# A change to a kernel

A Trainium2 kernel in raw Bass. Each change is traced through the code before it is run; then its result is given, and at the end why.

## The inputs

From the reference program:

~~~python
D_MODEL = 1024
BATCH = 1
SEQ = 256
DEPTH = 2
CHUNK = 64
Q_BLOCK = 128
N_A_LAYERS = DEPTH // 2
N_B_LAYERS = DEPTH - N_A_LAYERS
RWKV_HEAD = 64
RWKV_HEADS = D_MODEL // RWKV_HEAD
DECAY_LORA = 64
ICLR_LORA = 64
GATE_LORA = 160
LNX_EPS = 64e-5
MLA_HEADS = 16
QK_NOPE = 64
QK_ROPE = 32
V_HEAD = 64
Q_LORA = 384
KV_LORA = 256
ROPE_THETA = 10000.0
NEG_INF = -1e30
D_FF = 2816
CONV_W = 3
NORM_EPS = 1e-6
ROPE_THETA_2 = 500000.0
ROPE_FRACTION = 4
N_MIXERS = 2
DIFF_HEAD_DIM = 64
DIFF_HEADS = D_MODEL // (2 * DIFF_HEAD_DIM)
DIFF_V_DIM = 2 * DIFF_HEAD_DIM
DSA_HEAD_DIM = 64
DSA_HEADS = D_MODEL // DSA_HEAD_DIM
DSA_Q_RANK = D_MODEL // 4
IDX_HEADS = 8
IDX_DIM = 64
TOPK_MAX = 256
D_FF_2 = 4 * D_MODEL
N_DIFF_LAYERS = (DEPTH + 1) // 2
N_DSA_LAYERS = DEPTH // 2
_drawn_inputs = setup_inputs
def setup_inputs(seed=0):
    out = dict(first_inputs(seed))
    for name, value in second_inputs(seed + 1).items():
        if name != "x":
            out[name + "_2"] = value
    return out
def setup_inputs(seed=0):
    import zlib
    import numpy as np
    out = dict(_drawn_inputs(seed))
    spreads = {}
    factors = {'ffn_conv_b': 4.873,
     'a_w1': 6.473,
     'a_w2': 6.807,
     'norm_mix_2': 4.338,
     'norm_mlp_2': 3.507,
     'diff_q_norm_2': 8.0,
     'diff_k_norm_2': 8.0,
     'diff_lam_q1_2': 4.913,
     'diff_lam_k1_2': 8.0,
     'diff_subln_2': 5.899,
     'dsa_cq_norm_2': 7.153,
     'dsa_q_norm_2': 8.0,
     'dsa_k_norm_2': 8.0}
    for name, (base, spread) in spreads.items():
        noise = np.random.default_rng([zlib.crc32(name.encode()), seed]).standard_normal(out[name].shape)
        drawn = base * np.exp(spread * noise) if base else spread * noise
        out[name] = __import__('jax').numpy.asarray(drawn.astype(out[name].dtype))
    for name, factor in factors.items():
        out[name] = (out[name] * factor).astype(out[name].dtype)
    return out
~~~

## The kernel

This version passes the check below. Parts that the changes do not touch are left out, as marked.

~~~python
from contextlib import ExitStack
import math
import numpy as np
import concourse.bass as bass
from concourse import mybir
F32 = mybir.dt.float32
F32R = mybir.dt.float32r
I32 = mybir.dt.int32
ALU = mybir.AluOpType
ACT = mybir.ActivationFunctionType
AX_X = mybir.AxisListType.X
P = 128
# ... lines 13 to 15 left out
KT = D // P
# ... lines 17 to 37 left out
E05 = math.exp(-0.5)
LAM_INIT = 0.8 - 0.6 * math.exp(-0.3 * 0)
COLS = [("g0_mix", 8), ("g0_ffn", 8), ("g1_mix", 8), ("g_kv", 8), ("g1_ffn", 8), ("n0_mix", 8),
        ("n0_mlp", 8), ("n1_mix", 8), ("n1_mlp", 8), ("mu", 48), ("w0", 8), ("a0", 8), ("k_k", 8),
# ... lines 42 to 45 left out
CONSTS = [("ident", 128), ("eps", 2), ("blk16", 64), ("sel", 142), ("unit16", 16), ("amask", 384),
# ... lines 47 to 50 left out
CH = 64
NCK = T // CH
def offsets(table):
    at, out = 0, {}
# ... lines 55 to 58 left out
def program(nc, d, out_d):
    COL, NCOL = offsets(COLS)
    ROW, NROW = offsets(ROWS)
    CON, NCON = offsets(CONSTS)
    ctx = ExitStack()
    with ctx:
# ... lines 65 to 70 left out
        def over(name, base, at, shape, dt=F32R):
# ... lines 72 to 74 left out
        ps = ctx.enter_context(nc.psum_tensor("ps", [P, 8, 512], F32))
# ... lines 76 to 83 left out
        rows = sb("rows", [P, NROW])
        con = sb("con", [P, NCON])
# ... lines 86 to 105 left out
        def row(name):
            a, n = ROW[name]
            return rows[:, a:a + n]
        def cst(name):
            a, n = CON[name]
            return con[:, a:a + n]
        ident = cst("ident")
# ... lines 113 to 155 left out
        job_rdy = sem("job_rdy")
# ... lines 157 to 160 left out
        x_done = sem("x_done")
        f1_rdy = sem("f1_rdy")
        gc_rdy = sem("gc_rdy")
        ge_rdy = sem("ge_rdy")
        h_rdy = sem("h_rdy")
        hs_rdy = sem("hs_rdy")
        gate_rdy = sem("gate_rdy")
        half_rdy = sem("half_rdy")
        lo_rdy = sem("lo_rdy")
        xs_rdy = sem("xs_rdy")
        wk = {n: sem("wk_" + n) for n in
# ... lines 172 to 178 stand in the diff
               "k2d", "nab", "clean",
               "nsn", "neven", "nblk",
               "nrep", "nev", "nsol", "ex",
               "bt", "btc",
               "mm", "cpv", "cpa",
               "mean", "cen", "sqr", "rstd", "yn",
               "g", "gx", "cv", "bv"]}
        pool_c = sem("pool_c")
        qz_rdy = sem("qz_rdy")
        rs_rdy = sem("rs_rdy")
        uq_in = sem("uq_in")
# ... lines 190 to 262 left out
        JOBS = [("k", 4), ("lora", 2), ("wz", 4), ("r", 4), ("v", 2), ("bonus", 1),
                ("v2", 2), ("bk", 4), ("kvu", 8), ("qu", 8),
                ("qt1", 4), ("din", 8), ("din2", 4), ("sin", 4), ("uqx", 2),
                ("uqq", 4), ("sin2", 6), ("k3", 4)]
        J, NJ = offsets(JOBS)
# ... lines 268 to 270 left out
        def bank(j):
            return 4 + j % 4
# ... lines 273 to 289 left out
        def jobs_use(name, per_slot):
            def put(a0, n, j0):
                for s in range(n):
                    a_last[a0 + s] = (job_rdy, j0 + per_slot * (s + 1))
# ... lines 294 to 296 left out
        jobs_use("w_v", 2)(a_at["w_v"] + 1, 1, J["v2"][0])
# ... lines 298 to 303 left out
        for w, n in [("wo0", 2), ("ffn0", 11), ("wo1", 2), ("ffn1", 11), ("din", 6), ("wo2", 2),
                     ("mlp0", 8), ("sin", 5), ("wo3", 2), ("mlp1", 8)]:
            for c in range(n):
# ... lines 307 to 313 left out
                if w in ("din", "sin"):
                    a_free.append((job_rdy, in_job(w, c) + 2))
# ... lines 316 to 326 left out
        def a_half(w, slot, half):
            if w.startswith("ffn"):
                return ringA[:, slot, :].rearrange("p (k j n) -> p k j n", k=KT, j=2)[
                    :, :, :, half * P:(half + 1) * P]
            return ringA[:, slot, :].rearrange("p (k n) -> p k n", k=KT)[
# ... lines 332 to 345 left out
        AR = ARf.rearrange("p (k c j t) -> p k c j t", k=KT, c=NCK, j=2)
        ARg = ARf.rearrange("p (g j t) -> p g j t", g=KT * NCK, j=2)
# ... lines 348 to 350 left out
        bon = c(32)
# ... lines 352 to 355 left out
        lm = dl[:, T:T + KT * NCK]
# ... lines 357 to 361 left out
        kwl = [over("kwl0", "arena", 6144, [P, 2048]), over("kwl1", "rows", 1024, [P, 2048])]
# ... lines 363 to 365 left out
        def k_unit(s):
            if s < 2:
                return by_k(ringA[:, 1, 2048 * s:2048 * s + 2048])
            return by_k(vtok if s == 2 else rows[:, 3072:5120])
        vxh, vxl = over("vxh", "xn", 0, [P, KT, T]), over("vxl", "ringB", 0, [P, KT, T])
        vwh = [over("vwh%d" % i, base, at, [P, 2048])
               for i, (base, at) in enumerate((("arena", 12288), ("rows", 1024),
                                               ("ringB", 4096), ("ringB", 6144)))]
        def v_half(ap, i):
            return ap[:, (a_at["w_v"] + i // 2) % 2, 2048 * (i % 2):2048 * (i % 2) + 2048]
        btk = R[2].rearrange("p (j c) -> p j c", j=2)
        eN = kT_
        hflat = hT[:, :, :].rearrange("p k t -> p (k t)")
# ... lines 379 to 385 stand in the diff
        nprod, nprod1 = rows[:, 3072:3312], rows[:, 3312:3552]
        COLUMNS = [[15, 14, 3], [13, 12, 7], [11, 10, 9, 2], [8, 6, 5, 4, 1]]
        REP = {}
        for b_, widths in enumerate(COLUMNS):
            o_ = 512 * b_
            for w_ in widths:
                REP[BLK - 1 - w_] = (b_, o_, w_)
                o_ += H * w_
        Sst = [xn[:, 1, 512 * i:512 * i + 512] for i in range(2)]
        k2 = xx
        bT = aT
        ytok = hflat
# ... lines 398 to 412 left out
        def head_rows(i):
            return slice(CH * i, CH * i + CH)
# ... lines 415 to 423 left out
        c.at = 6528
# ... lines 425 to 435 left out
        c.at = 20480
# ... lines 437 to 439 left out
        m_v = rows[:, ROW["lnx_w"][0]:ROW["lnx_w"][0] + 2048].rearrange("p (t n) -> p t n", t=2)
# ... lines 441 to 460 left out
        c.at = 18432
# ... lines 462 to 467 left out
        KT8 = rows[:, 0:2048].rearrange("p (k t) -> p k t", k=8)
# ... lines 469 to 484 left out
        c.at = 16384
# ... lines 486 to 491 left out
        s_sq = rows[:, 2048:6144]
        s_uq = rows[:, 0:3072].rearrange("p (k n) -> p k n", k=2)
        s_uqh, s_uql = over("s_uqh", "rows", 3072, [P, 2, 1536]), over("s_uql", "rows", 0, [P, 2, 1536])
# ... lines 495 to 503 left out
        def fm(ap):
            return ap.rearrange("p (k t) -> p k t", k=KT)
# ... lines 506 to 516 left out
        for c_ in range(NCK):
            u_, more = 2 * c_, c_ < NCK - 1
# ... lines 519 to 545 left out
        def _(sp):
            xd = d["x"].rearrange("(t p) n -> p t n", p=P)
            sp.dma_start(x[:, 0, :], xd[:, 0, :]).then_inc(x_in, 16)
            sp.dma_start(con[:, 0:EARLY], d["con"][:, 0:EARLY]).then_inc(early_in, 16)
# ... lines 550 to 552 left out
            sp.dma_start(con[:, EARLY:], d["con"][:, EARLY:]).then_inc(con_in, 16)
# ... lines 554 to 560 left out
            def ffn_loads(w, gate_up):
                n = INST.index(w)
                a0, g0 = a_at[w], G0[w]
                def load_a(ch, par=None):
                    par = ch if par is None else par
                    ap = (a0 + par) % 2
                    if isinstance(ch, int):
                        s, v = a_last[a0 + ch - 2]
# ... lines 569 to 615 left out
            for dst, src in [(g2a_sb, d["a_g2"][0:P, :]),
                             *[(g2b_sb[32 * c:32 * c + 32, :], d["a_g2"][P:GLORA, :])
                               for c in range(NCK)]]:
                sp.dma_start(dst, src).then_inc(late_in, 16)
            sp.wait_ge(kp["wl"], 4)
            for dst, src in [(spread, d["spread"]),
                             *[(rows[head_rows(i), 4 * D:],
# ... lines 623 to 630 left out
            sp.wait_ge(wk["ex"], NCK)
            sp.dma_start(rows[:, 0:4 * D], d["rows"].to_broadcast([P, 4 * D])
# ... lines 633 to 655 left out
        def _(pe):
# ... lines 657 to 659 left out
            def turn_heads(name, half):
# ... lines 661 to 666 left out
                for t in range(NT):
                    for k in range(4 * half, 4 * half + 4):
                        o = (k % 2) * T + t * P
                        last = nc.tensor.transpose(ps[:, tbank(name, k // 2), o:o + P],
                                                   xn[:, t, k * P:(k + 1) * P], ident)
                        if t == 1 and k % 2:
                            last.then_inc(tp_rdy, 1)
            def turn16(name):
                for t in range(NT):
                    if name in XN:
                        pe.wait_ge(xn_rdy, 2 * XN[name] + t + 1)
                    for k in range(KT):
                        o = (k % 2) * T + t * P
                        dst = ps[:, tbank(name, k // 2), o:o + P]
                        if name in LATE:
# ... lines 682 to 685 left out
                            last = nc.tensor.transpose(dst, x[:, t, k * P:(k + 1) * P], ident)
# ... lines 687 to 692 left out
                        else:
                            last = nc.tensor.transpose(dst, xn[:, t, k * P:(k + 1) * P], ident)
                        if t == 1 and k % 2:
                            last.then_inc(tp_rdy, 1)
            def turn_tokens():
                rdy = 2 * XN["o0"]
                for c in range(NCK):
                    if c == NCK - 1:
                        keep(2, 0)
                    pe.wait_ge(*((wk["gx"], 1), (xn_rdy, rdy + 1), (wk["gx"], 2), (xn_rdy, rdy + 2))[c])
                    for p in range(KT):
                        o = (p % 2) * T + c * CH
                        for i in range(2):
                            r = head_rows(i)
                            last = mm(ps[r, tbank("o0", p // 2), o:o + CH],
                                      xnflat[r, c * 512 + p * CH:c * 512 + p * CH + CH],
                                      ident[r, CH * i:CH * i + CH], start=True, stop=True)
                        if c == NCK - 1 and p % 2:
                            last.then_inc(tp_rdy, 1)
            def warm(n):
                for _ in range(n):
                    mm(ps[:, 7, 0:P], ident, ident, start=True, stop=True)
            def keep(n, b):
                for _ in range(n):
                    mm(ps[:, b, 0:T], ident, con[:, 0:T], start=True, stop=True)
# ... lines 718 to 720 left out
            def job_bank(j):
                if j >= 4:
                    pe.wait_ge(job_out, j - 3)
                return bank(j)
            def token_jobs(a, j0, src, kts, chunks):
# ... lines 726 to 728 left out
                for n in chunks:
                    for t in range(NT):
                        b = job_bank(j)
# ... lines 732 to 735 left out
                        last.then_inc(job_rdy, 1)
# ... lines 737 to 797 left out
            def split_jobs(a, j0, name=None, between=None, inside=None):
                banks = (0, 1) if name else (job_bank(j0), job_bank(j0 + 1))
                split_slot(a, banks, name, job_rdy, between, inside)
# ... lines 801 to 906 left out
                chunk_walk(pe, w, step)
                if nf == 2:
                    second(NCH[w] - 1, 1, last_one=True)
            def feature_job(a0, j0, s, xi):
                a, j = a0 + s // 2, j0 + s
                if s % 2 == 0:
                    wait_a(a)
                b = job_bank(j)
                for q in range(2):
                    for k in range(KT):
                        o = k * 512 + (2 * (s % 2) + q) * P
# ... lines 918 to 931 stand in the diff
                        pe.wait_ge(vp["xl" if n else "xh"], 1)
                    for k in range(KT):
                        i = 2 * slot + k // 4
# ... lines 935 to 949 stand in the diff
                pe.wait_ge(wk["azo"], 1)
                for k in range(KT):
                    a0 = CON["sel"][0] + 14 - 2 * k
                    for j in range(4):
                        o = k * T + j * CH
                        last = mm(ps[32 * j:32 * j + 32, 0, 0:CH], con[:, a0:a0 + 32],
                                  xnflat[:, o:o + CH], start=(k == 0), stop=(k == KT - 1))
                last.then_inc(wk["ksum"], 1)
            def key_factors():
                pe.wait_ge(late_in, 16 * 8)
                pe.wait_ge(wk["kinv"], 1)
                pe.wait_ge(wk["azo"], 4)
                for k in range(KT):
                    for j in range(4):
                        r = slice(32 * j, 32 * j + 32)
                        last = mm(ps[:, j, k * CH:k * CH + CH], spread[r, k * P:(k + 1) * P],
                                  kinv[r, :], start=True, stop=True)
                last.then_inc(wk["kall"], 1)
            def block_products(half):
# ... lines 969 to 971 left out
                for c in (2 * half, 2 * half + 1):
                    for k in range(KT):
                        for i in range(2):
                            r = head_rows(i)
                            last = mm(ps[r, c, k * CH:k * CH + CH],
                                      fm(bT)[r, k, c * CH:c * CH + CH], AR[r, k, c, 0, :],
# ... lines 978 to 992 left out
            def token_turn(b, src, c):
                for p in range(KT):
                    for i in range(2):
                        r = head_rows(i)
                        last = mm(ps[r, b, p * CH:p * CH + CH], fm(src)[r, p, c * CH:c * CH + CH],
                                  ident[r, CH * i:CH * i + CH], start=True, stop=True)
# ... lines 999 to 1004 left out
            def key_part(s, q, part):
# ... lines 1006 to 1009 left out
                b = job_bank(J["k"][0] + s)
# ... lines 1011 to 1023 left out
            last.then_inc(job_rdy, 1)
            for s in range(1, 4):
# ... lines 1026 to 1028 left out
                last.then_inc(job_rdy, 1)
# ... lines 1030 to 1033 left out
            b = job_bank(j)
            for k in range(KT):
                for i in range(2):
# ... lines 1037 to 1039 left out
                    last = mm(ps[i * LORA:(i + 1) * LORA, b, 0:T], ringA[:, a % 2, o:o + LORA],
                              fm(MIXES[i][1])[:, k, :], start=(k == 0), stop=(k == KT - 1))
            last.then_inc(job_rdy, 1)
            b = job_bank(j + 1)
            xi = fm(MIXES[2][1])
# ... lines 1045 to 1050 left out
            for k in range(KT):
                o = k * wl + 2 * LORA + P
                for c in range(NCK):
                    last = mm(ps[32 * c:32 * c + 32, b, T:T + CH], ringA[:, a % 2, o:o + 32],
                              xi[:, k, c * CH:c * CH + CH], start=(k == 0), stop=(k == KT - 1))
            last.then_inc(job_rdy, 1)
            pe.wait_ge(const_in, 16 * 4)
            pe.wait_ge(job_out, J["lora"][0] + 1)
            for s in range(4):
                b = job_bank(J["wz"][0] + s)
                for q in range(2):
                    k = 2 * s + q
                    for i, (wsb, b2, done) in enumerate(((w2_sb, b, job_rdy), (a2_sb, s, wk["az"]))):
                        last = mm(ps[:, b2, q * T:(q + 1) * T], wsb[:, k * P:(k + 1) * P],
                                  lT[i * LORA:(i + 1) * LORA, 0:T], start=True, stop=True)
                        if q:
                            last.then_inc(done, 1)
            pe.wait_ge(xs_rdy, 10)
            for s in range(4):
                feature_job(a_at["w_r"], J["r"][0], s, fm(MIXES[4][1]))
                if s == 0:
                    key_sums()
                if s == 1:
                    key_factors()
            for half in range(2):
# ... lines 1076 to 1083 stand in the diff
            pe.wait_ge(wk["ops"], 1)
            for src in (bT, k2):
                for c in range(2):
                    token_turn(job_bank(j), src, c).then_inc(job_rdy, 1)
                    j += 1
            pe.wait_ge(wk["nev"], 8)
            for m, src in enumerate((bT, k2)):
                token_turn(2 + m, src, 2).then_inc(wk["bt"], 1)
            def need(u, name):
                pe.wait_ge(*EV_N[u, name])
            def gate_part(c, i, left, right, first):
                return mm(ps[head_rows(i), c, :], left,
# ... lines 1096 to 1101 left out
            def gates_narrow(cs):
                for i in range(2):
                    for c in cs:
                        r = slice(32 * c, 32 * c + 32)
# ... lines 1106 to 1108 left out
            for u, name in ORDER:
# ... lines 1110 to 1141 left out
                for q in range(4):
                    p = 4 * l + q
                    fq = slice(q * CH, q * CH + CH)
                    fp = slice(p * CH, p * CH + CH)
                    j0 = slice(2 * q * CH, 2 * q * CH + CH)
                    j1 = slice(2 * q * CH + CH, 2 * q * CH + 2 * CH)
                    v = chunk(vtok, c)[:, fp]
                    toks = slice(c * CH, c * CH + CH)
                    if name == "nb":
                        for i in range(2):
                            r = head_rows(i)
                            last = mm(ps[r, b, j0], fm(bT)[r, p, toks], AR[r, p, c, 1, :],
                                      start=True, stop=True)
                        for i in range(2):
                            r = head_rows(i)
                            last = mm(ps[r, b, j1], AR[r, p, c, 0, :], fm(bT)[r, p, toks],
                                      start=True, stop=True)
                    elif name == "sk":
                        for i in range(2):
                            r = head_rows(i)
                            last = mm(ps[r, b, 2 * q * CH:2 * q * CH + 2 * CH], fm(k2)[r, p, toks],
                                      AR[r, p, c, :, :].rearrange("p j t -> p (j t)"),
                                      start=True, stop=True)
                    elif name in ("MT", "y0", "h1", "h2", "h3"):
# ... lines 1166 to 1170 left out
                        for i in range(2):
                            r = head_rows(i)
                            last = mm(ps[r, b, fq], left[r], right[r], start=True, stop=True)
                    elif name == "rhs":
                        if c:
                            for i in range(2):
                                r = head_rows(i)
                                mm(ps[r, b, fq], AR[r, p, c, 0, :], S[r, fp], start=True, stop=False)
                        for i in range(2):
                            r = head_rows(i)
                            last = mm(ps[r, b, fq], AK[r, j0], v[r], start=(c == 0), stop=True)
                    elif name == "S":
                        for i in range(2):
                            r = head_rows(i)
                            mm(ps[r, b, fq], btk_at(1, c)[r, fp], v[r], start=True, stop=False)
                        for i in range(2):
                            r = head_rows(i)
                            last = mm(ps[r, b, fq], btk_at(0, c)[r, fp], L["u1"][r, fq],
                                      start=False, stop=True)
                    else:
                        if c:
                            for i in range(2):
                                r = head_rows(i)
                                mm(ps[r, b, fq], AR[r, p, c, 1, :], S[r, fp], start=True, stop=False)
                        for i in range(2):
                            r = head_rows(i)
                            mm(ps[r, b, fq], AK[r, j1], v[r], start=(c == 0), stop=False)
                        for i in range(2):
                            r = head_rows(i)
# ... lines 1200 to 1214 left out
            def small_turn(b0, src, kts, n):
                pe.wait_ge(pre["tsm"], n)
                for k in range(kts):
                    for t in range(NT):
                        o = (k % 2) * T + t * P
                        last = nc.tensor.transpose(ps[:, b0 + k // 2, o:o + P],
                                                   src[:, t, k * P:(k + 1) * P], ident)
# ... lines 1222 to 1244 left out
            def up(j0, w, cols_, hi, lo, wh, wl, n):
                for left, right, rdy in ((hi, wh, None), (lo, wh, dn["tl"]), (hi, wl, dn["lo"])):
                    if rdy is not None:
                        pe.wait_ge(rdy, n[0] if rdy is dn["tl"] else n[1])
                    for j in range(4):
                        if rdy is None:
                            job_bank(j0 + j)
                        t, o = j % 2, cols_[j // 2]
                        for k in range(len(wh)):
                            last = mm(ps[:, bank(j0 + j), 0:w], left[:, k, t * P:(t + 1) * P],
# ... lines 1255 to 1257 left out
                        if right is wl:
                            last.then_inc(job_rdy, 1)
            def heads_turn(s0, n, src, h0):
                for s in range(s0, s0 + n):
                    if 4 <= s < 10:
                        pe.wait_ge(dn["kto"], s - 3)
                    for i in range(4):
                        h, t = h0 + 2 * (s - s0) + i // 2, i % 2
                        last = nc.tensor.transpose(ps[0:QD, turn_at(s), i * P:(i + 1) * P],
                                                   src[:, t, h, :], ident)
                    last.then_inc(dn["kt"], 1)
            def turn_blocks(j0, blocks):
                for jj in range((len(blocks) + 1) // 2):
                    b = job_bank(j0 + jj)
                    for i in range(2 * jj, min(2 * jj + 2, len(blocks))):
                        src, w = blocks[i]
                        for t in range(NT):
                            o = (i % 2) * T + t * P
                            last = nc.tensor.transpose(ps[0:w, b, o:o + P], src(t), ident)
                    last.then_inc(job_rdy, 1)
            def attend(layer, qt, kt, v, dv, softs, values=None, behind_first=None,
# ... lines 1279 to 1291 left out
                def turn(h):
# ... lines 1293 to 1301 left out
                    for i in range(3):
                        last = nc.tensor.transpose(ps[:, b, i * P:(i + 1) * P],
                                                   pr[:, (per * h) % 4, i * P:(i + 1) * P], ident)
# ... lines 1305 to 1379 left out
            def last_job(b):
                return max(j for j in range(J["din2"][0] + 2) if bank(j) == b)
            def turn_pairs(j, banks):
                for i, b in enumerate(banks):
                    for k in (2 * i, 2 * i + 1):
                        for t in range(NT):
                            o = (k % 2) * T + t * P
                            last = nc.tensor.transpose(ps[:, b, o:o + P],
                                                       d_p[:, j, t, k * P:(k + 1) * P], ident)
                    last.then_inc(pre["dt"], 1)
            def value_part(half, left, right, first=False, last=None):
                a = a_at["din"] + 5
                for t in range(NT):
                    if first and t == 1:
                        pe.wait_ge(job_out, last_job(V5[1]) + 1)
                    for k in range(4 * half, 4 * half + 4):
                        o = (k % 4) * 512
                        ins = mm(ps[:, V5[t], :], left[:, k, t * P:(t + 1) * P],
                                 right[:, half, o:o + 512], start=(first and k == 0),
                                 stop=(last is job_rdy and k == KT - 1))
                    if last is job_rdy:
                        ins.then_inc(job_rdy, 1)
                if last is a_used:
                    ins.then_inc(a_used, 1)
            def values(part):
# ... lines 1405 to 1410 left out
                else:
                    pe.wait_ge(al_rdy, n + 1)
                    value_part(1, hTh, Al, last=job_rdy)
# ... lines 1414 to 1439 left out
            def turn_aside(b0, blocks):
                for i, src in enumerate(blocks):
                    for t in range(NT):
                        o = (i % 2) * T + t * P
                        last = nc.tensor.transpose(ps[:, b0 + i // 2, o:o + P], src(t), ident)
# ... lines 1445 to 1476 left out
            for j, off in ((J["uqx"][0], 1024), (J["uqq"][0], 0), (J["uqq"][0] + 2, 512)):
                for t in range(NT):
                    b = job_bank(j + t)
# ... lines 1480 to 1487 left out
                    last.then_inc(job_rdy, 1)
# ... lines 1489 to 1491 left out
            keep(2, job_bank(J["k3"][0]))
# ... lines 1493 to 1504 left out
        def _(act):
# ... lines 1506 to 1511 left out
            eps = con[:, CON["eps"][0]:CON["eps"][0] + 1]
            eps_l = con[:, CON["eps"][0] + 1:CON["eps"][0] + 2]
# ... lines 1514 to 1547 left out
            def turned(name, gain, gain2=None):
                n = TI[name]
                for k in range(4, 8):
# ... lines 1551 to 1556 left out
                    else:
                        nc.scalar.copy(hT[:, k, :], src).then_inc(ha_rdy, 1)
# ... lines 1559 to 1585 left out
            def res_norm(mi):
# ... lines 1587 to 1590 left out
                def summed(t, half):
                    o = slice(512 * half, 512 * half + 512)
# ... lines 1593 to 1604 left out
            def job(j, *copies, b=None):
                act.wait_ge(job_rdy, j + 1)
                for f in copies:
                    last = f(ps[:, bank(j) if b is None else b, :])
                last.then_inc(job_out, 1)
            def turned_split(name, gain=None, pairs_=range(4)):
                n = TI[name]
                for b in pairs_:
                    act.wait_ge(tp_rdy, 4 * n + b + 1)
                    if gain is None:
                        last = nc.scalar.copy(hTh[:, 2 * b:2 * b + 2, :].rearrange("p k t -> p (k t)"),
# ... lines 1616 to 1620 left out
            def round_slot(a, half):
# ... lines 1622 to 1625 left out
                nc.scalar.copy(k_half(Ah[:, half, :], a, 0), k_half(ringA[:, a % 2, :], a, half)
                               ).then_inc(ah_rdy, 1)
            def round_a(w, ch, par, half):
                a0, g0 = a_at[w], G0[w]
                ap = (a0 + par) % 2
                act.wait_ge(a_loaded[ap], ch * 16 + (32 * ((a0 + par) // 2 + 1) - 16 * par))
                if not isinstance(ch, int) or ch >= 1:
                    act.wait_ge(f1_rdy, ch * 2 + (2 * g0 + half - 1))
                nc.scalar.copy(a_split(w, Ah, half), a_half(w, ap, half)).then_inc(ah_rdy, 1)
            def round_b(w, ch, par, half):
# ... lines 1636 to 1640 left out
                nc.scalar.copy(Bh[:, half, 0:n], ringB[:, bp, half * n:(half + 1) * n]
# ... lines 1642 to 1645 left out
            def ffn(w, gelu, then=None, norm_name=None):
# ... lines 1647 to 1649 left out
                def step(ch, par):
                    last = isinstance(ch, int) and ch == NCH[w] - 1
                    for half in range(2):
# ... lines 1653 to 1657 left out
                        if not gelu or not (start or end):
# ... lines 1659 to 1662 left out
                            nc.scalar.copy(gup if gelu else hsum, ps[:, b:b + 2, c0:c0 + T]
# ... lines 1664 to 1678 left out
                    if then == "sin" and isinstance(ch, int) and ch == NCH[w] - 2:
                        act.wait_ge(uq_in, 16)
                        for k in range(2):
                            nc.scalar.copy(s_uqh[:, k, :], s_uq[:, k, :]).then_inc(uq["hi"], 1)
# ... lines 1683 to 1697 left out
            def turned_keys(j):
                for s in range(4):
                    job(j + s, lambda p: nc.scalar.copy(
                        KT8[:, 2 * s:2 * s + 2, :].rearrange("p k t -> p (k t)"), p))
            def feature_copies(j, dst, parts):
                for s in parts:
                    o = dst[:, 512 * s:512 * s + 512]
                    job(j + s, lambda p, o=o: nc.scalar.copy(o, p))
            def v_copies(j, half):
                for t in range(NT):
                    o = vtok[:, t * D + half * 512:t * D + half * 512 + 512]
                    job(j + t, lambda p, o=o: nc.scalar.copy(o, p))
            def k_round(s):
                act.wait_ge(k_in[s], 16)
                if s >= 2:
                    act.wait_ge(job_rdy, J["k"][0] + s - 1)
                nc.scalar.copy(by_k(kwh[:, s % 2, :]), k_unit(s)).then_inc(kp["wh"], 1)
# ... lines 1715 to 1719 left out
            for half in range(2):
                k_round(half)
                o = slice(4 * half, 4 * half + 4)
                act.wait_ge(xs_rdy, half + 1)
                nc.scalar.copy(kxh[:, o, :], fm(MIXES[3][1])[:, o, :]).then_inc(kp["xh"], 1)
# ... lines 1725 to 1731 left out
            job(j, lambda p: A_(lT[0:LORA, 0:T], p[0:LORA, 0:T], ACT.Tanh),
                lambda p: nc.scalar.copy(lT[LORA:2 * LORA, 0:T], p[LORA:2 * LORA, 0:T]))
            job(j + 1, lambda p: A_(sigg[:, 0:T], p[:, 0:T], ACT.Sigmoid),
                lambda p: A_(sigg[:, T:T + CH], p[:, T:T + CH], ACT.Sigmoid))
            j = J["wz"][0]
            for s in range(4):
                job(j + s, *[lambda p, q=q: A_(fm(zs)[:, 2 * s + q, :], p[:, q * T:(q + 1) * T],
                                               ACT.Sigmoid, bias=col("w0", 2 * s + q))
                             for q in range(2)])
            for s in range(4):
                act.wait_ge(wk["az"], s + 1)
                for q in range(2):
                    last = A_(fm(aT)[:, 2 * s + q, :], ps[:, s, q * T:(q + 1) * T], ACT.Sigmoid,
                              bias=col("a0", 2 * s + q))
# ... lines 1746 to 1748 left out
            A_(kinv, ps[:, 0, 0:CH], ACT.Sqrt).then_inc(wk["kroot"], 1)
            def r_copy(s):
                job(J["r"][0] + s, lambda p: nc.scalar.copy(rT[:, 512 * s:512 * s + 512], p))
            def v_copy(j, half, t):
                o = 256 * half
                job(j + t, *[lambda p, c2=c2, i=i: nc.scalar.copy(
                    chunk(vtok, 2 * t + c2)[head_rows(i), o:o + 256].rearrange("p (q n) -> p q n", q=4),
                    p[head_rows(c2), :].rearrange("p (q i n) -> p q i n", q=4, i=2)[:, :, i, :])
                    for c2 in range(2) for i in range(2)])
            def v_round(i, free=None, n=1):
# ... lines 1759 to 1762 left out
                nc.scalar.copy(vwh[i][:, :], v_half(ringA, i)).then_inc(vp["wh"], 1)
            def even_blocks(half):
                act.wait_ge(wk["nsn"], half + 1)
                for b in range(4):
                    r = slice(32 * b, 32 * b + 32)
                    o = 32 * (b % 2)
                    last = nc.scalar.copy(
# ... lines 1770 to 1773 left out
            def rows_copy(ch):
                if ch:
                    act.wait_ge(wk["nsol"], ch)
                for b, widths in enumerate(COLUMNS):
                    act.wait_ge(wk["nrep"], 4 * ch + b + 1)
                    n = H * sum(widths)
                    nc.scalar.copy(nrep[:, 512 * b:512 * b + n], ps[:, b, 0:n]
# ... lines 1781 to 1783 left out
            A_(eQ, zs, ACT.Exp).then_inc(wk["exp"], 1)
            r_copy(1)
            act.wait_ge(wk["k2d"], 1)
            A_(eN, Lc, ACT.Exp, scale=-1.0).then_inc(wk["exp"], 1)
            r_copy(2)
            v_round(0, wk["exp"], 1)
            v_round(1)
            act.wait_ge(wk["nab"], 1)
            act.wait_ge(xs_rdy, 12)
            nc.scalar.copy(vxh[:, :, :], fm(MIXES[5][1])).then_inc(vp["xh"], 1)
            r_copy(3)
            for half in range(2):
                even_blocks(half)
            A_(ARg[:, :, 1, :], Lc.rearrange("p (g t) -> p g t", t=CH), ACT.Exp).then_inc(wk["exp"], 1)
            A_(cl, cl, ACT.Exp).then_inc(wk["exp"], 1)
            v_round(2, job_rdy, J["r"][0] + 4)
# ... lines 1800 to 1807 stand in the diff
            j = J["bk"][0]
            for m in range(2):
                for s in range(2):
                    o = btk[:, m, s * 512:(s + 1) * 512]
                    job(j, lambda p, o=o: nc.scalar.copy(o, p))
                    j += 1
            for m in range(2):
                act.wait_ge(wk["bt"], m + 1)
                nc.scalar.copy(btk_at(m, 2), ps[:, 2 + m, :]).then_inc(wk["btc"], 1)
            def gn_square(c):
                act.wait_ge(wk["cen"], c + 1)
                A_(dl, chunk(ytok, c), ACT.Square).then_inc(wk["sqr"], 1)
            def gn_root(c):
                root("lnxc%d" % c, gs_[:, 32 + 8 * c:40 + 8 * c], gs_[:, 8 * c:8 * c + 8], HD, eps_l)
            for u, name in ORDER:
# ... lines 1823 to 1829 left out
                nc.scalar.copy(dst, ps[:, lane_bank(u, name), 0:256]).then_inc(wk["cpa"], 1)
# ... lines 1831 to 1842 left out
            act.wait_ge(wk["g"], NCK)
# ... lines 1844 to 1853 left out
            def round_m(i, rdy, n):
                act.wait_ge(rdy, n)
                nc.scalar.copy(MW[i][0], MW[i][1]).then_inc(dn["hi"], 1)
# ... lines 1857 to 1859 left out
            def head_roots(half):
                o = slice(4 * half, 4 * half + 4)
# ... lines 1862 to 1864 left out
            def attend(layer, softs):
                s_, pr, pT = soft(softs)
# ... lines 1867 to 1869 left out
                def turned_p(h):
                    act.wait_ge(pre["pt"], h0 + h + 1)
                    nc.scalar.copy(pT[:, (h0 + h) % 2, :], ps[:, turn_bank(h0, h, diff), 0:384]
# ... lines 1873 to 1880 left out
                for u in range(16):
# ... lines 1882 to 1887 left out
                    A_(pr[:, i, 0:P], s_[:, (u0 + u) % 3, 0:P], ACT.Exp, bias=nm[:, 0:1],
                       scale=-1.0, accum_out=sm[:, 0:1])
                    A_(pr[:, i, P:384], s_[:, (u0 + u) % 3, P:384], ACT.Exp, bias=nm[:, 1:2],
                       scale=-1.0, accum_out=sm[:, 1:2]).then_inc(pre["e"], 1)
                    if diff and u % 2 and u >= 3:
                        turned_p(u // 2 - 1)
                        if u == 7:
                            for t in range(NT):
                                act.wait_ge(job_rdy, J["din2"][0] + 3 + t)
# ... lines 1897 to 1942 left out
            for q in range(4):
# ... lines 1944 to 1946 left out
                for t in range(NT):
                    def kpart(p):
                        return nc.scalar.copy(m_k[:, t, 4 * q:4 * q + 4, 0:64],
                                              p.rearrange("p (h n) -> p h n", h=4)[:, :, 0:64])
                    def vpart(p):
                        return nc.scalar.copy(
                            m_v[:, t, q * 256:(q + 1) * 256].rearrange("p (h n) -> p h n", h=4),
                            p.rearrange("p (h n) -> p h n", h=4)[:, :, 64:128])
                    job(j, kpart, vpart)
                    j += 1
            j = J["qu"][0]
            for q in range(4):
                for t in range(NT):
                    job(j, lambda p: nc.scalar.copy(m_q[:, t, 4 * q:4 * q + 4, :],
# ... lines 1961 to 1963 left out
            for s in range(4):
                job(J["qt1"][0] + s, lambda p: nc.scalar.copy(
                    m_QT[0:QD, 2 * s:2 * s + 2, :].rearrange("p h t -> p (h t)"), p[0:QD, :]))
            for s in range(8, 12):
                act.wait_ge(dn["kt"], s + 1)
                h = 2 * s - 8
                nc.scalar.copy(m_QT[0:QD, h:h + 2, :].rearrange("p h t -> p (h t)"),
# ... lines 1971 to 1993 left out
            for s in range(5):
# ... lines 1995 to 2003 left out
                for t in range(NT):
                    job(in_job("din", s) + t, lambda p: scaled(
# ... lines 2006 to 2010 left out
            for i, b in enumerate((0, 2, 3, 5)):
                diff_turned(5 + i, b, lambda p: nc.scalar.copy(
# ... lines 2013 to 2031 left out
            def sin_out(s):
                w = min(512, DSA_IN - 512 * s)
                for t in range(NT):
                    job(in_job("sin", s) + t,
# ... lines 2036 to 2048 left out
            for t in range(NT):
                job(J["uqx"][0] + t, lambda p: nc.scalar.copy(s_qi[:, t, :], p))
            for q in range(2):
                for t in range(NT):
                    job(J["uqq"][0] + 2 * q + t,
                        lambda p: nc.scalar.copy(s_q[:, t, q * 512:(q + 1) * 512], p))
            head_root("sq", 0)
            for s in range(2):
                aside(2 + s, s, lambda p: nc.scalar.copy(
                    s_QIT[:, 2 * s:2 * s + 2, :].rearrange("p h t -> p (h t)"), p))
            aside(4, 2, lambda p: nc.scalar.copy(s_KIT, p[:, 0:T]))
# ... lines 2060 to 2088 left out
        def _(pool):
# ... lines 2090 to 2095 left out
            def head_gains():
# ... lines 2097 to 2102 left out
                a = CON["turned"][0]
                for name in ("dqk", "sqk"):
                    ins = G.tensor_scalar(col(name, 0), col(name, 0), con[:, a:a + 1],
                                          con[:, a + 1:a + 2], ALU.mult, ALU.add)
# ... lines 2107 to 2139 left out
            def with_bonus(c, dst):
                v = chunk(vtok, c)
                link(G.tensor_tensor(groups(dst), groups(v), bc(bon[:, 8 * c:8 * c + 8], 2, 64), ALU.mult))
                return G.tensor_tensor(dst, dst, row("lnx_b")[:, 0:512], ALU.add)
            def group_norm(c):
# ... lines 2145 to 2148 left out
                link(with_bonus(c, chunk(vtok, c)))
# ... lines 2150 to 2172 left out
            pool.wait_ge(job_rdy, J["v2"][0] + 2)
            with_bonus(3, bv3).then_inc(wk["bv"], 1)
# ... lines 2175 to 2210 left out
        def _(dve):
# ... lines 2212 to 2224 left out
            def norm(name, tiles=range(NT)):
                for t in () if name in LATE else tiles:
                    dve.wait_ge(rms_rdy, 2 * NI[name] + t + 1)
                    link(V.reciprocal(st[:, 4 + t:5 + t], st[:, 2 + t:3 + t]))
                    V.tensor_scalar(diag[:, t, :], ident, st[:, 4 + t:5 + t], None, ALU.mult
# ... lines 2230 to 2244 left out
            def rest_part(w, part):
                o = slice(4 * part, 4 * part + 4)
# ... lines 2247 to 2256 left out
            def res_norm(mi, gain, following, w):
                lo, hi = slice(0, 512), slice(512, D)
# ... lines 2259 to 2281 left out
            def res_late(mi, gain):
                lo, hi = slice(0, 512), slice(512, D)
# ... lines 2284 to 2457 left out
            xf = fm(xx)
# ... lines 2459 to 2462 left out
            def mix(n_, half):
                i, buf = MIXES[n_]
                for k in range(4 * half, 4 * half + 4):
                    last = V.scalar_tensor_tensor(fm(buf)[:, k, :], xf[:, k, :],
# ... lines 2467 to 2480 left out
            for half in range(2):
                o = slice(4 * half, 4 * half + 4)
                dve.wait_ge(kp["xh"], half + 1)
                V.tensor_tensor(kxl[:, o, :], fm(MIXES[3][1])[:, o, :], kxh[:, o, :].bitcast(F32),
# ... lines 2485 to 2492 left out
            inv = con[:, CON["inv2"][0]:CON["inv2"][0] + 8]
# ... lines 2494 to 2517 left out
            dve.wait_ge(job_rdy, J["lora"][0] + 1)
# ... lines 2519 to 2548 left out
            V.reciprocal(kinv, kinv).then_inc(wk["kinv"], 1)
# ... lines 2550 to 2561 left out
            dve.wait_ge(wk["exp"], 1)
# ... lines 2563 to 2567 left out
            dve.wait_ge(wk["exp"], 2)
# ... lines 2569 to 2611 left out
            r_products(3).then_inc(wk["rkp"], 1)
            dve.wait_ge(wk["rkp"], 1)
            link(V.tensor_tensor(k2, k2, eN, ALU.mult))
            dve.wait_ge(wk["exp"], 4)
# ... lines 2616 to 2725 left out
            def attend(layer, dv, softs, scale, add):
                s_, pr, _ = soft(softs)
# ... lines 2728 to 3028 left out
def constants():
    con, ncon = offsets(CONSTS)
# ... lines 3031 to 3056 left out
def kernel(**inputs):
# ... lines 3058 to 3078 left out
    con, masks = constants()
# ... lines 3080 to 3118 left out
~~~

## The check

Each version is built for the chip and then run in the instruction-level simulator with its race detector on. The run must end, and the outputs must be finite and agree with the reference within bounds. A version can fail by a data race, a semaphore race, a deadlock, NaN or inf, wrong values, a read of memory that it has not written, or a refusal by the build. The simulator fills memory that was never written with NaN and refuses most reads of bytes that still belong to an earlier tile.

## Change 1, to the kernel above

~~~diff
--- before.py
+++ after.py
@@ -172,7 +172,7 @@
               ["ang", "cs",
                "sq", "rkp",
                "lc", "kkn",
-               "exp",
+               "exp", "bsum", "bsc",
                "ops", "clr",
                "az", "azo",
                "ksum", "kroot", "kinv", "kall",
@@ -379,7 +379,7 @@
         xnflat = xn[:, :, :].rearrange("p t n -> p (t n)")
         eQ = xnflat
         spread, picks = rows[:, 3072:4096], lo2[:, 0:(BLK - 1) * P]
-        kinv = rows[:, 0:CH]
+        kinv, bsum = rows[:, 0:CH], rows[:, CH:2 * CH]
         nblk = [rows[:, o:o + 256].rearrange("p (h n) -> p h n", h=H) for o in (256, 3552)]
         X = rows[:, 512:1024].rearrange("p (c h n) -> p c h n", c=2, h=H)
         nrep = rows[:, 1024:3072]
@@ -918,14 +918,7 @@
                         last = mm(ps[:, b, q * T:(q + 1) * T], ringA[:, a % 2, o:o + P],
                                   xi[:, k, :], start=(k == 0), stop=(k == KT - 1))
                 last.then_inc(job_rdy, 1)
-            def bonus_part(b, p, c, i):
-                o, s_ = c * KT + p, CON["sel"][0] + 14 + i
-                return mm(ps[head_rows(i), b, o:o + 1], fm(hflat)[:, p, c * CH:c * CH + CH],
-                          con[:, s_:s_ + 1], start=True, stop=True)
-            def value_job(slot, j, t, with_bonus=False):
-                if with_bonus:
-                    pe.wait_ge(wk["rkp"], 1)
-                    b2 = job_bank(J["bonus"][0])
+            def value_job(slot, j, t):
                 b = job_bank(j + t)
                 for n, (x_, low) in enumerate(((vxh, False), (vxl, False), (vxh, True))):
                     if n < 2:
@@ -935,15 +928,27 @@
                         w = v_half(ringAl, i) if low else vwh[i][:, :]
                         if k % 4 == 0 and n != 1:
                             pe.wait_ge(vp["wl" if low else "wh"], i + 1)
-                        if with_bonus and n < 2:
-                            for q in range(2):
-                                for h in range(2):
-                                    ins = bonus_part(b2, k, 2 * n + q, h)
-                            if n and k == KT - 1:
-                                ins.then_inc(job_rdy, 1)
                         last = mm(ps[:, b, :], x_[:, k, t * P:(t + 1) * P],
                                   w[:, (k % 4) * 512:(k % 4) * 512 + 512],
                                   start=(n == 0 and k == 0), stop=(low and k == KT - 1))
+                last.then_inc(job_rdy, 1)
+            def bonus_sums():
+                pe.wait_ge(wk["rkp"], 1)
+                b = job_bank(J["bonus"][0])
+                for k in range(KT):
+                    a0 = CON["sel"][0] + 14 - 2 * k
+                    for c in range(NCK):
+                        last = mm(ps[32 * c:32 * c + 32, b, 0:CH], con[:, a0:a0 + 32],
+                                  fm(hflat)[:, k, c * CH:c * CH + CH],
+                                  start=(k == 0), stop=(k == KT - 1))
+                last.then_inc(wk["bsum"], 1)
+            def bonus_turn():
+                b = bank(J["bonus"][0])
+                pe.wait_ge(wk["bsc"], 1)
+                for c in range(NCK):
+                    for i in range(2):
+                        last = mm(ps[head_rows(i), b, CH + c * KT:CH + (c + 1) * KT], bsum,
+                                  ident[:, 32 * c + i:32 * c + 16 + i:2], start=True, stop=True)
                 last.then_inc(job_rdy, 1)
             def key_sums():
                 pe.wait_ge(wk["sq"], 1)
@@ -1076,8 +1081,10 @@
                 block_products(half)
             for t in range(NT):
                 value_job(0, J["v"][0], t)
+            bonus_sums()
             block_rows(0)
-            value_job(1, J["v2"][0], 0, with_bonus=True)
+            bonus_turn()
+            value_job(1, J["v2"][0], 0)
             block_rows(1)
             value_job(1, J["v2"][0], 1)
             j = J["bk"][0]
@@ -1800,8 +1807,10 @@
             v_round(3)
             v_copy(J["v"][0], 0, 0)
             v_copy(J["v"][0], 0, 1)
+            act.wait_ge(wk["bsum"], 1)
+            nc.scalar.copy(bsum, ps[:, bank(J["bonus"][0]), 0:CH]).then_inc(wk["bsc"], 1)
             rows_copy(0)
-            job(J["bonus"][0], lambda p: nc.scalar.copy(bon, p[:, 0:32]))
+            job(J["bonus"][0], lambda p: nc.scalar.copy(bon, p[:, CH:CH + 32]))
             v_copy(J["v2"][0], 1, 0)
             rows_copy(1)
             v_copy(J["v2"][0], 1, 1)
~~~

### Trace

1. Hunks in order.
 - Semaphores `wk["bsum"]` and `wk["bsc"]` are added.
 - `bsum = rows[:, CH:2 * CH]` is named beside `kinv`.
 - `bonus_part` and the interleaving inside `value_job` go.
 - `bonus_sums` (PSUM bank of the bonus job, columns 0:64) and `bonus_turn` (same bank, columns 64:96) come in.
 - PE order becomes v jobs, `bonus_sums`, `block_rows(0)`, `bonus_turn`, v2 job 0.
 - ACT gains a wait on `bsum` and a copy before `rows_copy(0)`, and the `bon` copy reads `p[:, CH:CH + 32]`.

2. Job numbers. JOBS give k 0-3, lora 4-5, wz 6-9, r 10-13, v 14-15, bonus 16, v2 17-18, bk 19-22. Banks `4 + j % 4` give v 6, 7; bonus 4; v2 5, 6; bk 7, 4, 5, 6. `job_rdy` must reach 17 from the bonus, then 18 from v2. In the new PE order the two v jobs give 15 and 16, `bonus_sums` increments only `wk["bsum"]`, `bonus_turn` gives 17 and `value_job(1, ..., 0)` gives 18. The `last.then_inc(job_rdy, 1)` of `value_job` is re-added at its end, and the diff's context keeps the closing increment of `bonus_turn`. Every job still increments once.

3. Does bank 4 come free? `job_bank(16)` waits `job_out >= 13`, so job 12 (`r_copy(2)`) has been copied out. `bonus_turn` uses `bank(...)` with no such wait, but it writes only behind `wait_ge(wk["bsc"], 1)`, which the ACT copy of `ps[:, 4, 0:CH]` increments on completion. ACT has thus left the bank when PE writes it again. ACT in turn reads columns 64:96 only after `job_rdy >= 17`. Job 20, next in bank 4, waits `job_out >= 17`, the bonus copy. `rows_copy` reads banks 0-3, so `block_rows(0)` between the two phases appears to stay in those banks, though its body is left out.

4. Arithmetic of `bonus_sums`. For k = 0 the stationary window is sel columns 14..45. Columns 14 and 15, the two half selectors of the old `bonus_part`, land on output rows 0 and 1. For k = 3 the window starts at 8, so they land on rows 6 and 7; for k = 7 it starts at 0, rows 14 and 15. Row 32c + 2k + i therefore gathers head 2k + i, provided the other sel columns in the window do not touch those rows. `key_sums` uses the identical windows and needs the same property. Moving operand `fm(hflat)[:, k, c*CH:...]` is [128, 64], output [32, 64] at partition 32c.

5. Accumulation flags. `start=(k == 0)` is issued for four c, each in its own 32-partition quadrant. The Trainium skill's PSUM page says a first matmul clears bits for the bank times the quadrants written, so c = 1 does not disturb c = 0. k = 1..7 add. All 128 partitions of columns 0:64 are written, so the ACT copy of full height reads nothing stale.

6. Arithmetic of `bonus_turn`. The output is `bsum.T @ ident[...]`: stationary [128, 64], moving `ident[:, 32c+i : 32c+16+i : 2]`. For c = 0, i = 0 the columns are 0, 2, ..., 14, eight of them. For c = 1, i = 1 they are 33..47; for c = 3, i = 1 they are 97..111, inside 128. Output [64, 8] fits `CH + c*KT : CH + (c+1)*KT`. Element (64i + t, 64 + 8c + p) equals bsum[32c + i + 2p, t], head 2p + i at token 64c + t. The old code put exactly that at column c*KT + p. The last range ends at 96, which matches `p[:, CH:CH + 32]` into `bon` of 32 columns.

7. Could unused rows (16..31 of each quadrant) spoil the identity product? They are finite sums of products by constants, and identity zeros remove them. NaN would need an unwritten sel column, and `key_sums` already reads those columns. Each output is started and stopped by one matmul, so clearing has no open group to harm. Both operands are fp32 in SBUF, as with `ident` elsewhere, and no GpSimd operand reaches PSUM.

8. Bytes of `bsum`: rows columns 64..127. Printed neighbours are `kinv` 0:64, `nblk` 256:512, X 512:1024, `nrep` 1024:3072, `kwl1` and `vwh1` from 1024, and `spread` 3072. None overlaps. Uses of rows 64:128 in left-out lines cannot be seen.

9. Overwrite of `bsum` by the load `rows[:, 0:4 * D]`, which waits `wk["ex"] >= NCK`. Is the PE read over by then? ACT's `rows_copy(1)` stands behind `job(J["bonus"][0], ...)`, which waits for `bonus_turn`. The extraction of the second half of the solve presumably needs `nrep` from `rows_copy(1)`. The producers of `ex` are left out, but on that dependence the load is ordered. Later views such as `KT8` are written after the chunk walk.

10. `hflat` lifetime. It is now read earlier, still after `wk["rkp"] >= 1`, and all reads finish before the `job_rdy` 17 that formerly marked them done, since PE matmuls complete in order. Any writer of `ytok` that waited for the bonus keeps its protection.

11. Cycle of waits. ACT after both `v_copy` calls waits `bsum`; PE after both v jobs waits `rkp` and `job_out` 13, already given by ACT's `r_copy(2)`. `rkp` comes from DVE's `r_products(3)`, fed by `r_copy(3)`, earlier on ACT. Previously PE ran `block_rows(0)` before needing `rkp`, so does DVE need `nrep` before `r_products(3)`? Printed DVE order is `exp` 2, ..., `r_products(3)`, `k2 * eN`, then `exp` 4, then 110 left-out lines. ACT emits `exp` 3 and 4 before `rows_copy(0)`, which suits a solve placed after that wait, but lines 2569 to 2611 are not printed. This is the main residual doubt.

12. The rest of the handshake: PE runs `block_rows(0)` with no dependence on `bsc`; ACT copies `bsum`, increments `bsc`, then waits `nrep` 1..4 in `rows_copy(0)`. PE waits `bsc`, already due, then emits job 17's predecessor. No mutual wait appears. `job_bank(17)` needs `job_out >= 14`, long met.

13. Two more semaphores join the list; the total is not fully printed, though the visible names leave room. Each has one increment and one wait for 1, so neither is ambiguous.

14. Weighing: no fault is established. The riskiest new access is the PE rewrite of bank 4 after the sums, closed by `pe.wait_ge(wk["bsc"], 1)`; next is the use of rows 64:128. The earlier `rkp` wait carries a small hang risk in unseen DVE order. The forecast is a pass.

Verdict before the run: it passes the check (chance of passing: 83 in 100).

### Result

The version passed the check. It also gave the right result on a Trainium2 chip.

## Why change 1 passed

A near version failed with a data race:

~~~text
PsumBankConflict: PSUM bank conflict (core 0): PE WRITE(ps) and the earlier PE WRITE(ps) both use PSUM bank 4, partitions 0-31, and nothing orders them: the earlier instruction is PE instruction #586 and engine PE is only synchronized with PE instructions through #570. PSUM collision: two Tensor Engine matmuls from different row tiles (stationary operands at SBUF partitions 0 and 32, tiling mode 32x64) write the same PSUM bank quadrant (partitions 0-63 and 0-63) without ordering. The PE array runs different row tiles of one tiling mode concurrently; on trn2 this is NRT error 1004 (PSUM_COLLISION) at 4 or more fp32 columns per matmul and silently wrong sums at 1-2 columns.
[cut]
~~~

From that version to this one:

~~~diff
--- before.py
+++ after.py
@@ -947,8 +947,7 @@
                 pe.wait_ge(wk["bsc"], 1)
                 for c in range(NCK):
-                    r = slice(32 * c, 32 * c + 32)
                     for i in range(2):
-                        last = mm(ps[head_rows(i), b, CH + c * KT:CH + (c + 1) * KT], bsum[r, :],
-                                  ident[r, 32 * c + i:32 * c + 16 + i:2], start=True, stop=True)
+                        last = mm(ps[head_rows(i), b, CH + c * KT:CH + (c + 1) * KT], bsum,
+                                  ident[:, 32 * c + i:32 * c + 16 + i:2], start=True, stop=True)
                 last.then_inc(job_rdy, 1)
             def key_sums():
~~~

The place most easily broken is `bonus_turn`: eight matmuls all write bank 4, and those of one `i` share the same 64 partitions for `c` = 0 to 3. Passing `bsum` and `ident[:, 32 * c + i:32 * c + 16 + i:2]` whole makes every stationary operand span all 128 partitions, so there is one row tile and TensorE's issue order suffices. The near version sliced both operands with `r = slice(32 * c, 32 * c + 32)`. The message names stationary operands at partitions 0 and 32, tiling mode 32x64, both writing partitions 0-63 of bank 4. The pair is likely `c` = 0 and `c` = 1 at `i` = 0.

The rule is in the message and in the Trainium skill's PSUM page: different row tiles of one tiling mode may not write one bank and quadrant unordered. Each matmul writes eight columns, in the range for which both give error 1004.

The wider contraction adds nothing, because `ident` is zero outside the chosen rows. The extra `bsum` rows are finite: `bonus_sums` uses 32-column windows for four chunks and so fills all 128 partitions of columns 0:64. Its own four column tiles contract over full height and land in separate quadrants. `wk["bsum"]` and `wk["bsc"]` order the ACT copy between both PE phases.

The trace in hindsight. The deciding operand shape appears in step 6, "stationary [128, 64]", and step 7 explains why the spare rows are harmless. Neither asks which row tile each matmul uses, and step 14 calls the `bsc` wait the riskiest point, so the real hazard was met by its numbers but not recognised. Step 5 handles clearing by quadrant, a different question. Steps 3, 8, 9 and 11 lean on left-out lines: the body of `block_rows`, other uses of `rows` 64:128, the producers of `ex`, and the DVE order before `r_products(3)`. The simulator run ended clean, which settles those doubts for the checker, and the chip run gave the right result.

To carry over. When small matmuls write the same PSUM bank and quadrant, check the start partition and height of each stationary operand: slices at different 32-row offsets are different row tiles and, in one tiling mode, need ordering, while full-height operands with zeros outside the wanted rows stay in one.
